# A change to a kernel

A Trainium2 kernel in Tile. Each change is traced through the code before it is run; then its result is given, and at the end why.

## The inputs

From the reference program:

~~~python
D_MODEL = 1024
BATCH = 1
SEQ = 1024
DEPTH = 1
GRID_W = 64
CTX_LEN = 256
N_MIXERS = 2
RMS_EPS = 1e-6
S5_GROUP = 16
S5_GROUPS = D_MODEL // S5_GROUP
S5_STATE = 64
S5_DT_MIN = 1e-3
S5_DT_MAX = 1e-1
SSD_EXPAND = 2
SSD_D_INNER = SSD_EXPAND * D_MODEL
SSD_HEAD_DIM = 64
SSD_HEADS = SSD_D_INNER // SSD_HEAD_DIM
SSD_GROUPS = 8
SSD_STATE = 128
SSD_CONV = 5
SSD_CHUNK = 128
SSD_CONV_CH = SSD_D_INNER + 2 * SSD_GROUPS * SSD_STATE
SSD_PROJ = SSD_D_INNER + SSD_CONV_CH + 2 * SSD_HEADS
SSD_DT_MIN = 1e-3
SSD_DT_MAX = 1e-1
N_EXPERTS = 16
N_EXPERT_GROUPS = 4
EXPERTS_PER_GROUP = N_EXPERTS // N_EXPERT_GROUPS
TOP_K = 2
D_EXPERT = 512
F32 = jnp.float32
kernel_name = 'hybrid_s5_ssd_moe_prefix_dit'
~~~

The reference program's inputs, by name, type and shape:

~~~text
x: float32 [1, 1024, 1024]
c: float32 [1, 1024]
ctx: float32 [1, 256, 1024]
c_ctx: float32 [1024]
mod_w: float32 [1, 1024, 6144]
mod_b: float32 [1, 6144]
norm1_g: float32 [1, 1024]
norm2_g: float32 [1, 1024]
final_g: float32 [1024]
s5_lam_re: float32 [1, 2, 64, 64]
s5_lam_im: float32 [1, 2, 64, 64]
s5_log_dt: float32 [1, 2, 64]
s5_b_re: float32 [1, 64, 64, 16]
s5_b_im: float32 [1, 64, 64, 16]
s5_c_re: float32 [1, 64, 16, 64]
s5_c_im: float32 [1, 64, 16, 64]
s5_d: float32 [1, 1024]
s5_glu_w: float32 [1, 1024, 2048]
s5_glu_b: float32 [1, 2048]
ssd_in_w: float32 [0, 1024, 6208]
ssd_conv_w: float32 [0, 5, 4096]
ssd_conv_b: float32 [0, 4096]
ssd_dt_bias: float32 [0, 2, 32]
ssd_a_log: float32 [0, 2, 32]
ssd_d: float32 [0, 32]
ssd_norm_g: float32 [0, 2048]
ssd_out_w: float32 [0, 2048, 1024]
router_w: float32 [1024, 16]
router_b: float32 [16]
moe_w1: float32 [1, 16, 1024, 512]
moe_w3: float32 [1, 16, 1024, 512]
moe_w2: float32 [1, 16, 512, 1024]
~~~

## The kernel

This version passes the check below. Parts that the changes do not touch are left out, as marked.

~~~python
import math
from contextlib import ExitStack
import concourse.bass as bass
import concourse.tile as tile
from concourse import mybir
from concourse._compat import with_exitstack
F32 = mybir.dt.float32
F16 = mybir.dt.float16
I32 = mybir.dt.int32
AF = mybir.ActivationFunctionType
ALU = mybir.AluOpType
PSUM = bass.MemoryType.PSUM
DRAM = bass.MemoryType.DRAM
P = 128
D = 1024
NG = 64
T = 8
NB = 8
NBATCH = NG // NB
CH = 128
CC = 32
CS = CC + CH
NE = 16
FE = 512
MAGIC = 12582912.0
TWO_PI = 2.0 * math.pi
WS = 64.0
ORDER = ("C X H Ra MB MO SX T1 GT E LX Y W",
         "U Rb C X H TG T0 K GTR Y MM",
         "GLO C X H Rc MB MO SX T1 GT E LX Y W",
         "U C X H TG T0 K Y MM")
F0 = 4
FB = (2, 3, 3)
EPS = 1e-6
def _split(v, bits):
    m, e = math.frexp(v)
    s = 2.0 ** bits
    return math.ldexp(round(m * s) / s, e)
@with_exitstack
def hybrid_kernel(ctx, tc, x, xu, ctxs, cc, mod_w, mod_b, mbn, n2g, fg, lam_re, lam_im, log_dt,
                  b_ri, c_ri, d_rep, glu_w, glu_b, router_w, router_b, w1, w3, w2, out):
    nc = tc.nc
    V, S, G, PE = nc.vector, nc.scalar, nc.gpsimd, nc.tensor
    def tt(o, a, b, op, eng=None):
        (eng or V).tensor_tensor(out=o, in0=a, in1=b, op=op)
    def ts(o, a, s1, s2, op0, op1=None, eng=None):
        if op1 is None:
            (eng or V).tensor_scalar(o, a, s1, None, op0=op0)
        else:
            (eng or V).tensor_scalar(o, a, s1, s2, op0=op0, op1=op1)
    def stt(o, a, s, b, op0, op1):
        V.scalar_tensor_tensor(out=o, in0=a, scalar=s, in1=b, op0=op0, op1=op1)
    def rsqrt(pool, o, v, n, w, nm):
        it = pool.tile([P, w], I32, tag="rsi", name=f"rsi{nm}")
        a = pool.tile([P, w], F32, tag="rsa", name=f"rsa{nm}")
        ts(it[:n], v.bitcast(I32), 1, None, ALU.arith_shift_right)
        ts(it[:n], it[:n], -1.0, 1597463007.0, ALU.mult, ALU.add)
        y = it[:n].bitcast(F32)
        for i in range(3):
            tt(a[:n], y, y, ALU.mult)
            stt(a[:n], a[:n], -0.5, v, ALU.mult, ALU.mult)
            d = o if i == 2 else y
            stt(d, a[:n], 1.5, y, ALU.add, ALU.mult)
    def bc(ap, dims):
        return bass.AP(tensor=ap.tensor, offset=ap.offset, ap=[list(ap.ap[0])] + dims)
    ctx.enter_context(tc.manual_schedule())
    dr = ctx.enter_context(tc.tile_pool(name="dr", bufs=1, space=DRAM))
    cp = ctx.enter_context(tc.tile_pool(name="cp", bufs=1))
    rawp = ctx.enter_context(tc.tile_pool(name="rawp", bufs=1))
    rawt = [rawp.tile([P, 2048], F32, name=f"raw{i}") for i in range(4)]
    nld = [0]
    def ld(name):
        nld[0] += 1
        return rawt[(nld[0] - 1) % 4]
    ident = cp.tile([P, P], F32, name="ident")
    ii = cp.tile([P, P], I32, name="ii")
    G.iota(ii, pattern=[[1, P]], base=0, channel_multiplier=-1)
    ts(ident, ii, 0.0, None, ALU.is_equal)
    tri = cp.tile([P, P], F16, name="tri")
    ts(tri, ii, 0.0, None, ALU.is_gt)
    ones = cp.tile([P, P], F16, name="ones")
    V.memset(ones, 1.0)
    lst = cp.tile([P, P], I32, name="lst")
    dst = cp.tile([P, P], I32, name="dst")
    nei = cp.tile([P, NE], I32, name="nei")
    nki = cp.tile([P, NE], I32, name="nki")
    jsel = [cp.tile([P, P], F32, name=f"jsel{i}") for i in range(2)]
    modd = dr.tile([2, 6 * D], F32, name="modd")
    TW = D + 2
    tokd = dr.tile([D, TW], F32, name="tokd")
    x1d = dr.tile([D + P, D], F32, name="x1d")
    gstack = ExitStack()
    gtp = gstack.enter_context(tc.tile_pool(name="gtp", bufs=1))
    gT = [gtp.tile([P, NBATCH, 2, 4, CH], F16, name=f"gT{i}") for i in range(2)]
    with ExitStack() as sx:
        mp = sx.enter_context(tc.tile_pool(name="mp", bufs=1))
        px = sx.enter_context(tc.tile_pool(name="px", bufs=2, space=PSUM))
        pm_ = sx.enter_context(tc.tile_pool(name="pm", bufs=1, space=PSUM))
        pz = sx.enter_context(tc.tile_pool(name="pz", bufs=2, space=PSUM))
        pyy = sx.enter_context(tc.tile_pool(name="pyy", bufs=1, space=PSUM))
        def mbank(name):
            return pz.tile([P, 512], F32, tag="m", name=name)
        bb = mp.tile([P, NG, 2, 16], F32, name="bb")
        cr = mp.tile([P, NG, 2, 16], F32, name="cr")
        wg = [mp.tile([P, T, NG], F32, name=f"wg{i}") for i in range(3)]
        wy = [mp.tile([P, T, NG], F32, name=f"wy{i}") for i in range(2)]
        m8 = mp.tile([P, NG], F32, name="m8")
        f8 = mp.tile([P, NG], F32, name="f8")
        gs = mp.tile([P, 4, NG], F32, name="gs")
        rr = mp.tile([P, CS], F32, name="rr")
        dk = mp.tile([P, 16, 16], F32, name="dk")
        ij = mp.tile([P, CS], F32, name="ij")
        hpi = mp.tile([P, 1], F32, name="hpi")
        sc = mp.tile([P, 8, 32], F32, name="sc")
        G.memset(sc[:, :, 2:], 0.0)
        bpads = [mp.tile([P, 4, 2, 32], F32, name=f"bpad{i}") for i in range(3)]
        NX = 2 + D // P
        def mod_load(part, kb):
            wt = ld(f"mw{part}_{kb}")
            nc.sync.dma_start(wt, mod_w[kb * P:(kb + 1) * P, part * 2048:(part + 1) * 2048])
            return wt
        def mod_mm(part, kb, wt, pm):
            for j in range(4):
                PE.matmul(pm[32 * j:32 * j + 32, :], sc[:, kb, :], wt[:, j * 512:(j + 1) * 512],
                          start=(kb == 0), stop=(kb == 7), tile_position=(0, 32 * j))
        def mod_bias(part):
            bt = rawp.tile([P, 512], F32, tag="mb", bufs=1, name=f"mb{part}")
            st["mb", part] = bt
            for j in range(4):
                nc.sync.dma_start(bt[32 * j:32 * j + 32, :],
                                  bass.AP(tensor=mod_b.tensor, offset=mod_b.offset + part * 2048 + j * 512, ap=[[0, 32], [1, 512]]))
        def mod_out(part, pm):
            bt = st.pop(("mb", part))
            tt(bt, pm, bt, ALU.add)
            for j in range(4):
                o0 = part * 2048 + j * 512
                nc.sync.dma_start(modd[0:1, o0:o0 + 512], bt[32 * j:32 * j + 1, :])
        with tc.tile_pool(name="dp", bufs=1) as dp:
            cnt = [0]
            def tmp(n=NG):
                cnt[0] += 1
                return dp.tile([P, n], F32, name=f"dt{cnt[0]}")
            lr, li, ldt = tmp(), tmp(), tmp()
            ccs = dp.tile([P, 8, 2], F32, name="ccs")
            dre = dp.tile([P, 16], F32, name="dre")
            em = dp.tile([P, 16], F32, name="em")
            mbt = mp.tile([P, 24], F32, name="mbt")
# ... lines 148 to 153 left out
            br = dp.tile([P, NG, 2, 16], F32, name="br")
# ... lines 155 to 160 left out
            xst = [dp.tile([P, 2, D], F32, name="xst")]
# ... lines 162 to 169 left out
            pm0 = pm_.tile([P, 512], F32, tag="pm", name="pm0")
            for kb in range(4):
                mod_mm(0, kb, cw[kb], pm0)
                cw.append(mod_load(0, kb + 4))
            G.iota(ij, pattern=[[1, CS]], base=0, channel_multiplier=0, allow_small_or_imprecise_dtypes=True)
            pi_ = dp.tile([P, 1], I32, name="pi_")
            G.iota(pi_, pattern=[[1, 1]], base=0, channel_multiplier=1)
            for bp in bpads:
                G.memset(bp, 0.0)
            def pcolf(op, v):
                a = dp.tile([P, 1], I32, name=f"pi{op}{v}")
                b = mp.tile([P, 1], F32, name=f"pf{op}{v}")
                ts(a, pi_, v, None, op)
                V.tensor_copy(b, a)
                return b
            mc, mg = mp.tile([P, 16], F32, name="mc"), mp.tile([P, 8], F32, name="mg")
            p7, p15 = pcolf(ALU.bitwise_and, 7), pcolf(ALU.bitwise_and, 15)
# ... lines 187 to 191 left out
            def vexp(o, y, n):
                k, r, p, yc = tmp(n), tmp(n), tmp(n), tmp(n)
                ki = dp.tile([P, n], I32, name=f"ki{cnt[0]}")
# ... lines 195 to 210 left out
            vexp(me, ee, 2 * NG)
            V.tensor_copy(m8, me[:, NG:])
            mag = me[:, :NG]
            th, k, r = tmp(), tmp(), tmp()
# ... lines 215 to 236 left out
            pw = [dp.tile([P, 9, NG], F32, name=f"pw{i}") for i in range(2)]
# ... lines 238 to 248 left out
            v1, v2 = tmp(4 * NG), tmp(4 * NG)
            def power(lo, n):
                m = lo - 1
                w = n * NG
                xr, xi = pw[0][:, 1:1 + n], pw[1][:, 1:1 + n]
# ... lines 254 to 258 left out
                tt(a2, xi, bi_, ALU.mult)
                tt(pw[0][:, lo:lo + n], a1, a2, ALU.subtract)
                tt(a1, xr, bi_, ALU.mult)
                tt(a2, xi, br_, ALU.mult)
                tt(pw[1][:, lo:lo + n], a1, a2, ALU.add)
            tt(t1, lr, lr, ALU.mult)
            tt(t2, li, li, ALU.mult)
# ... lines 266 to 276 left out
            def b16(a):
                return bc(a, [[1, NG], [0, 16]])
            power(2, 1)
            power(3, 2)
            power(5, 4)
            F, B_ = slice(0, 64), slice(64, 128)
            for i in range(2):
                sg = -1.0 if i else 1.0
                S.activation(wg[i][F], pw[i][F, 7::-1], AF.Copy)
                S.activation(wg[i][B_], pw[i][B_, 0:8], AF.Copy)
# ... lines 287 to 289 left out
            u1 = dp.tile([P, NG, 16], F32, name="u1")
            u2 = dp.tile([P, NG, 16], F32, name="u2")
# ... lines 292 to 297 left out
            acc = mp.tile([P, NX], F32, name="acc")
            def stat(q):
                for i in range(2):
                    S.activation(xst[q][:, i], xst[q][:, i], AF.Square, accum_out=acc[:, 2 * q + i:2 * q + i + 1])
# ... lines 302 to 306 left out
        wk = sx.enter_context(tc.tile_pool(name="wk", bufs=1))
        NQ = NG // 4
        st = {}
        def load_x(Q):
            xq = wk.tile([P, 4, CS], F32, tag="xq", bufs=2, name=f"xq{Q}")
            nc.sync.dma_start(xq, xu[Q].rearrange("p (g c) -> p g c", g=4))
            st["x", Q] = xq
        def b1(a, ri, g0):
            return bc(a[:, g0, ri], [[32, 4], [0, T], [1, 16]])
        def wb(a, g0):
            return bc(a[:, 0, g0:g0 + 1], [[1, 4], [NG, T], [0, 16]])
        def tab_g(Q, eng):
            pr = [wk.tile([P, 4, T * 16], F32, tag=f"G{i}", name=f"G{Q}_{i}") for i in range(4)]
            for i, (ri, w) in enumerate(((0, 0), (1, 2), (0, 1), (1, 0))):
                tt(pr[i].rearrange("p g (s k) -> p g s k", k=16), b1(bb, ri, 4 * Q), wb(wg[w], 4 * Q), ALU.mult, eng)
            st["pr", Q] = pr
        def tab_y(Q, ri, eng):
            if ri == 0:
                st["Y", Q] = wk.tile([P, 4, 2, 10, 16], F32, tag="Y", bufs=4, name=f"Y{Q}")
            ye = st["Y", Q]
            ya = wk.tile([P, 4, T, 16], F32, tag="ya", name=f"ya{Q}_{ri}")
            tt(ya, b1(cr, 0, 4 * Q), wb(wy[ri], 4 * Q), ALU.mult, eng)
            tt(ye[:, :, ri, 1:9], b1(cr, 1, 4 * Q), wb(wy[1 - ri], 4 * Q), ALU.mult, eng)
            tt(ye[:, :, ri, 1:9], ya, ye[:, :, ri, 1:9], ALU.subtract if ri else ALU.add, eng)
        def edges(Q):
            ye, bp = st["Y", Q], bpads[Q % 3]
            for ri in range(2):
                S.activation(ye[:, :, ri, 0::9], bc(cr[:, 4 * Q, ri], [[32, 4], [0, 2], [1, 16]]), AF.Copy, scale=-1.0 if ri else 1.0)
            for d in range(2):
                hs = slice(64 * d, 64 * d + 64)
                S.activation(bp[hs, :, :, 16 * d:16 * d + 16], bb[hs, 4 * Q:4 * Q + 4], AF.Copy)
        def prep_gt(Q):
            pr = st.pop(("pr", Q))
            gt = wk.tile([P, 4, 2, P], F32, tag="GT", bufs=2, name=f"GT{Q}")
            for ri in range(2):
                pb = mbank(f"pgt{Q}_{ri}")
                for i in range(4):
                    for a in range(2):
                        PE.matmul(pb[:, i * P:(i + 1) * P], pr[2 * ri + a][:, i], ident, is_transpose=True,
                                  start=(a == 0), stop=(a == 1))
                S.activation(gt[:, :, ri], pb.rearrange("p (g m) -> p g m", g=4), AF.Copy)
            st["GT", Q] = gt
        def mtiles(Q):
            st["M", Q] = wk.tile([P, 4, P], F32, tag="M", bufs=3, name=f"M{Q}")
        def prep_k(Q):
            ye, bp = st["Y", Q], bpads[Q % 3]
            ks = wk.tile([P, 160], F32, tag="ks", name=f"ks{Q}")
# ... lines 354 to 364 left out
            Kd = dr.tile([4, 2, 16, 160], F32, name=f"Kd{Q}")
            Ld = dr.tile([16, 4, 15, 16], F32, name=f"Ld{Q}")
            Md = dr.tile([T, 64, P], F32, name=f"Md{Q}")
# ... lines 368 to 370 left out
            nc.sync.dma_start(Md.rearrange("s q m -> q s m"),
                              bass.AP(tensor=Ld.tensor, offset=Ld.offset + 7 * 16, ap=[[240, 64], [-16, T], [1, P]]))
            if ("M", Q) not in st:
                mtiles(Q)
            nc.sync.dma_start(st["M", Q], Md.rearrange("s (k g) m -> (s k) g m", g=4))
        def rot_t(b):
            sn = wk.tile([P, 8, 2, CS], F32, tag="sn", bufs=2, name=f"sn{b}")
            co = wk.tile([P, 8, CS], F32, tag="co", bufs=2, name=f"co{b}")
            st["rot", b] = sn, co
        def rot_a(b):
            if ("rot", b) not in st:
                rot_t(b)
            sn, co = st["rot", b]
            for g in range(8):
                S.activation(sn[:, g, 0], ij, AF.Identity, scale=f8[:, 8 * b + g:8 * b + g + 1])
        def rot_b(b):
            sn, co = st["rot", b]
            return [lambda: ts(co, sn[:, :, 0], MAGIC, None, ALU.add),
                    lambda: stt(sn[:, :, 0], co, -MAGIC, sn[:, :, 0], ALU.add, ALU.subtract)]
        def rot_c(b):
            sn, co = st["rot", b]
            S.activation(co, sn[:, :, 0], AF.Abs)
            S.activation(sn[:, :, 1], sn[:, :, 0], AF.Sin, scale=TWO_PI)
            S.activation(sn[:, :, 0], sn[:, :, 0], AF.Sin, scale=-TWO_PI)
            S.activation(co, co, AF.Sin, scale=-TWO_PI, bias=hpi)
        RS = {0: rot_a, 2: rot_b, 3: rot_c}
        def scale_x(Q):
            xq = st["x", Q]
            tt(xq, xq, bc(rr, [[0, 4], [1, CS]]), ALU.mult, G)
        def prep_u(Q):
            g0 = 4 * Q
            xq = st.pop(("x", Q))
            u = wk.tile([P, 4, CC + CS], F32, tag="U", bufs=3, name=f"U{Q}")
            for i in range(4):
                S.activation(u[:, i, CC:CS], xq[:, i, CC:], AF.Identity,
                             scale=gs[:, 1, g0 + i:g0 + i + 1], bias=gs[:, 0, g0 + i:g0 + i + 1])
            uc = wk.tile([P, 4, CC], F32, tag="uc", name=f"uc{Q}")
            st["U", Q] = u
            def ctx_scale():
                tt(uc, xq[:, :, 0:CC], bc(gs[:, 3, g0:g0 + 1], [[1, 4], [0, CC]]), ALU.mult)
            def ctx_shift():
                tt(bc(u, [[CC + CS, 4], [CS, 2], [1, CC]]), bc(uc, [[CC, 4], [0, 2], [1, CC]]),
                   bc(gs[:, 2, g0:g0 + 1], [[1, 4], [0, 2], [0, CC]]), ALU.add)
            return [ctx_scale, ctx_shift]
        def x_mm(n):
            Q, h = divmod(n, 2)
            gt, u = st["GT", Q], st["U", Q]
            xb = px.tile([P, 2, 512], F32, tag="x", name=f"xb{n}")
            for i in range(2):
                gl = 2 * h + i
                for ri in range(2):
                    o = xb[:, i, ri * CS:(ri + 1) * CS]
                    PE.matmul(o[0:64], gt[:, gl, ri, 0:64], u[:, gl, 0:CS], start=True, stop=True, tile_position=(0, 0))
                    PE.matmul(o[64:128], gt[:, gl, ri, 64:128], u[:, gl, CS + CC - 1:CC - 1:-1],
                              start=True, stop=True, tile_position=(0, 64))
            st["X", n] = xb[:, :, :2 * CS].rearrange("p i (r c) -> p i r c", r=2)
        def chain(n, fills):
            lo = CC - 1
            a = n + 1 if n + 1 < 2 * NQ else None
            z = n if n >= 0 else None
            def tabs(m):
                sn, co = st["rot", m // 4]
                return sn, co, 2 * (m % 4)
            def scan(k):
                if a is not None:
                    ri, i = divmod(k, 2)
                    V.tensor_tensor_scan(xa[:, i, ri], bc(m8[:, 2 * a + i:2 * a + i + 1], [[0, CS]]), xa[:, i, ri], 0.0,
                                         op0=ALU.mult, op1=ALU.add)
            if a is not None:
                xa = st["X", a]
                sna, coa, ga = tabs(a)
                r2 = wk.tile([P, 2, 2, CS], F32, tag="r2", name=f"r2_{a}")
                tt(r2, xa[:, :, ::-1], sna[:, ga:ga + 2], ALU.mult)
                tt(xa, xa, bc(coa[:, ga], [[CS, 2], [0, 2], [1, CS]]), ALU.mult)
            if z is not None:
                sv = st.pop(("X", z))[:, :, :, lo:lo + CH]
                snz, coz, gz = tabs(z)
                hq = wk.tile([P, 2, 2, CH], F32, tag="hq", bufs=2, name=f"hq{z}")
                q2 = wk.tile([P, 2, 2, CH], F32, tag="q2", name=f"q2_{z}")
                tt(q2, sv[:, :, ::-1], snz[:, gz:gz + 2, ::-1, lo:lo + CH], ALU.mult)
            if a is not None:
                tt(xa, xa, r2, ALU.add)
            if z is not None:
                tt(hq, sv, bc(coz[:, gz, lo:], [[CS, 2], [0, 2], [1, CH]]), ALU.mult)
            scan(0)
            if z is not None:
                tt(hq, hq, q2, ALU.add)
                st["hq", z] = hq
            scan(1)
            if fills:
                fills.pop(0)()
            scan(2)
            if fills:
                fills.pop(0)()
            scan(3)
            while fills:
                fills.pop(0)()
        def hcopy(n):
            hq = st.pop(("hq", n))
            hf = wk.tile([P, 2, 2, CH], F32, tag="hf", bufs=1, name=f"hf{n}")
            S.activation(hf[0:64], hq[0:64], AF.Copy)
            S.activation(hf[64:128], hq[64:128, :, :, ::-1], AF.Copy)
            st["hf", n] = hf
        def y_mm(n):
            Q, h = divmod(n, 2)
            b, gb = Q // 2, 4 * (Q % 2) + 2 * h
            hf, u, ye, mt_ = st.pop(("hf", n)), st["U", Q], st["Y", Q], st["M", Q]
            yb = pyy.tile([P, 512], F32, tag="y", name=f"y{n}")
            for i in range(2):
                yo = yb[:, i * P:(i + 1) * P]
                PE.matmul(yo, u[:, 2 * h + i, CC:CS], mt_[:, 2 * h + i], start=True, stop=False)
                for ri in range(2):
                    PE.matmul(yo, hf[:, i, ri], ye[:, 2 * h + i, ri, 1:9].rearrange("p t k -> p (t k)"),
                              start=False, stop=(ri == 1))
            if n % 4 == 0:
                st["gx"] = wk.tile([P, T, P], F32, tag="gx", name=f"gx{b}")
            gx = st["gx"]
            S.activation(gx[:, :, gb * 16:(gb + 2) * 16].rearrange("p t (g k) -> p g t k", k=16),
                         yb[:, :256].rearrange("p (g t k) -> p g t k", g=2, t=T), AF.Gelu_apprx_tanh)
        def g_tr(b):
            gx = st["gx"]
            for q in range(2):
                pb = mbank(f"pgx{b}_{q}")
                for i in range(4):
                    PE.transpose(pb[:, i * P:(i + 1) * P], gx[:, 4 * q + i], ident)
                pv = pb.rearrange("p (t c) -> p t c", t=4)
                S.activation(gT[q][:, b, 0], pv, AF.Copy)
                st["pgx", b, q] = pv
        def g_lo(b):
            return [lambda q=q: tt(gT[q][:, b, 1], st.pop(("pgx", b, q)), gT[q][:, b, 0], ALU.subtract) for q in range(2)]
        for Q in range(2):
            load_x(Q)
        mtiles(0)
        ee_ = wk.tile([P, 2, 8, 16], F32, tag="gx", name="ee_")
# ... lines 505 to 528 left out
        rn = mp.tile([P, NX], F32, name="rn")
        rsqrt(mp, rn, acc, P, NX, "x")
        rm = wk.tile([P, NX, 16], F32, tag="uc", name="rm")
        tt(rm, bc(rn, [[1, NX], [0, 16]]), bc(mc, [[0, NX], [1, 16]]), ALU.mult)
        pr_ = mbank("prr")
        PE.matmul(pr_[:, :CS], es_.rearrange("p s k -> p (s k)"), rm.rearrange("p j c -> p (j c)"), start=True, stop=True)
        V.tensor_copy(rr, pr_[:, :CS])
        rot_c(0)
        scale_x(0)
        mod_mm(0, 7, cw[7], pm0)
        m0 = rawp.tile([P, 512], F32, tag="mb", bufs=1, name="m0")
# ... lines 540 to 543 left out
        gv = mp.tile([P, 2, 2, 8], F32, name="gv")
# ... lines 545 to 547 left out
        gm_ = wk.tile([P, 32, 8], F32, tag="ya", name="gm_")
        tt(gm_, bc(gv, [[1, 32], [0, 8]]), bc(mg, [[0, 32], [1, 8]]), ALU.mult)
        pg = mbank("pg")
        PE.matmul(pg[:, :4 * NG], ek.rearrange("p s k -> p (s k)"), gm_.rearrange("p v g -> p (v g)"), start=True, stop=True)
        V.tensor_copy(gs.rearrange("p v g -> p (v g)"), pg[:, :4 * NG])
        for f in prep_u(0):
            f()
        x_mm(0)
        scale_x(1)
        load_x(2)
        wts_ = [mod_load(1, i) for i in range(2)]
        edges(1)
        prep_gt(1)
        prep_k(1)
        fills = []
        def task(k, n):
            h, Q = n % 2, n // 2
            b = n // 4 + 1
            if k == "C" and n < 2 * NQ:
                chain(n, fills)
            elif k == "X" and n < 2 * NQ - 2:
                x_mm(n + 2)
            elif k == "H" and 0 < n <= 2 * NQ:
                hcopy(n - 1)
            elif k == "Y" and 0 < n <= 2 * NQ:
                y_mm(n - 1)
            elif k in ("Ra", "Rb", "Rc") and n >= 0 and b < NBATCH:
                fills.extend({"Ra": rot_a, "Rb": rot_b, "Rc": rot_c}[k](b) or [])
            elif k == "MB" and Q in (3, 7):
                mod_bias(1 + Q // 4)
            elif k == "MO" and Q in (4, 8):
                mod_out(Q // 4, pmx[0])
            elif k == "SX" and 1 < Q + 2 < NQ:
                scale_x(Q + 2)
            elif k == "TG" and Q + 3 < NQ:
                tab_g(Q + 3, G)
            elif k == "T0" and Q + 3 < NQ:
                tab_y(Q + 3, 0, G)
            elif k == "T1" and Q + 2 < NQ:
                tab_y(Q + 2, 1, G)
            elif k == "K" and n > 0 and Q + 2 < NQ:
                prep_k(Q + 2)
            elif k == "GT" and Q + 2 < NQ:
                prep_gt(Q + 2)
            elif k == "E" and Q + 2 < NQ:
                edges(Q + 2)
            elif k == "U" and Q + 2 < NQ:
                fills.extend(prep_u(Q + 2))
            elif k == "LX" and Q + 3 < NQ:
                load_x(Q + 3)
            elif k == "GTR" and n >= 5:
                g_tr(n // 4 - 1)
            elif k == "GLO" and n >= 6:
                fills.extend(g_lo((n - 1) // 4 - 1))
            elif k == "W" and 0 <= Q + 1 < 8 and h == 0:
                if Q < 8 and Q % 4 == 0:
                    pmx[0] = pm_.tile([P, 512], F32, tag="pm", name=f"pm{1 + Q // 4}")
                if Q < 7:
                    wts_.extend(mod_load(1 + (Q + 1) // 4, 2 * ((Q + 1) % 4) + i) for i in range(2))
            elif k == "MM" and 0 <= Q < 8:
                for i in range(2):
                    mod_mm(1 + Q // 4, 2 * (Q % 4) + i, wts_.pop(0), pmx[0])
        pmx = [None]
        for n in range(-1, 2 * NQ + 2):
            for k in ORDER[n % 4].split():
                task(k, n)
        for f in g_lo(NQ // 2 - 1):
            f()
    pieces = [(nm, hf) for nm in ("w1", "w3", "w2") for hf in range(2)]
    srcs = {"w1": (w1, 8), "w3": (w3, 8), "w2": (w2, 4)}
    def load_raw(e, i, eng=None):
        nm, hf = pieces[i]
        src, kb = srcs[nm]
        k2 = kb // 2
        (eng or nc.sync).dma_start(rawt[i].rearrange("p (k f) -> p k f", k=k2),
                          src[e, hf * k2 * P:(hf + 1) * k2 * P].rearrange("(k p) f -> p k f", p=P))
# ... lines 624 to 626 left out
    def w8(a, k):
        return a.rearrange("p (k f) -> p k f", k=k)
    W = [{}, {}]
    for nm, t_ in (("w1", gT[0]), ("w3", gT[1])):
        fl = t_.rearrange("p b h t c -> p (b h t c)")
        W[0][nm] = [w8(fl[:, i * 4096:(i + 1) * 4096], 8) for i in range(2)]
    def split(e, i, q, pool=False):
        nm, hf = pieces[i]
        o = hf * 2048 + q * 1024
        hi, lo = [a.rearrange("p k f -> p (k f)")[:, o:o + 1024] for a in W[e % 2][nm]]
        rw_ = rawt[i][:, q * 1024:(q + 1) * 1024]
        S.activation(hi, rw_, AF.Copy, scale=WS)
        if pool:
            ts(rw_, rw_, WS, None, ALU.mult, eng=G)
            tt(lo, rw_, hi, ALU.subtract, G)
        else:
            stt(lo, rw_, WS, hi, ALU.mult, ALU.subtract)
    with ExitStack() as sx:
        gwp = sx.enter_context(tc.tile_pool(name="gwp", bufs=1))
        gp = sx.enter_context(tc.tile_pool(name="gp", bufs=1))
        gl2 = sx.enter_context(tc.tile_pool(name="gl2", bufs=2))
        pzz = sx.enter_context(tc.tile_pool(name="pzz", bufs=2, space=PSUM))
        pmm = sx.enter_context(tc.tile_pool(name="pmm", bufs=3, space=PSUM))
        pac = sx.enter_context(tc.tile_pool(name="pac", bufs=1, space=PSUM))
        def mbank(name):
            return pmm.tile([P, 512], F32, tag="m", name=name)
        raws = {}
        def glu_load(h, j):
            raws[h, j] = ld(f"graw{h}_{j}")
            nc.sync.dma_start(raws[h, j].rearrange("p (k f) -> p k f", k=2), glu_w[h, 2 * j:2 * j + 2].rearrange("k p f -> p k f"))
        for j in range(4):
            glu_load(0, j)
        def brow(name, src, off, n=D, pool=None, tag=None):
            t_ = (pool or gp).tile([P, n], F32, name=name, **({"tag": tag} if tag else {}))
            nc.sync.dma_start(t_, bass.AP(tensor=src.tensor, offset=src.offset + off, ap=[[0, P], [1, n]]))
            return t_
        hold = {}
        def load_xr(t):
            xr = gl2.tile([P, D], F32, tag="xr", name=f"xr{t}")
            nc.sync.dma_start(xr, xv_[t])
            hold["x", t] = xr
        gw = [[gwp.tile([P, 8, 2, 512], F16, name=f"gw{h}_{i}") for i in range(2)] for h in range(2)]
        def glu_split(h, kb):
            r_ = raws[h, kb // 2].rearrange("p (k i f) -> p k i f", k=2, i=2)[:, kb % 2]
            hi, lo = gw[h][0][:, kb], gw[h][1][:, kb]
            S.activation(hi, r_, AF.Copy, scale=WS)
            stt(lo, r_, WS, hi, ALU.mult, ALU.subtract)
        g1r = brow("g1r", modd, 2 * D)
        gbr = brow("gbr", glu_b, 0, 2 * D)
        load_xr(0)
        rt = sx.enter_context(tc.tile_pool(name="rt", bufs=1))
        nt = [0]
        def rtile(shape, dt=F32):
            nt[0] += 1
            return rt.tile([P] + shape, dt, name=f"rt{nt[0]}")
        def red(o, a, op):
            V.tensor_reduce(out=o, in_=a, axis=mybir.AxisListType.X, op=op)
# ... lines 684 to 710 left out
        pls = pac.tile([P, 512], F32, tag="acc", name="plst")
        def route_a(a, b):
            w = b - a
            r = slice(a, b)
            def v(t_, dims):
                return bc(t_[:, a], dims)
            tt(sel[:, r].rearrange("p t g e -> p t (g e)"), sall[:, r], bc(rbr, [[0, w], [1, NE]]), ALU.add)
            tt(pr[:, r, :, 0:3], sel[:, r, :, 0:3], sel[:, r, :, 1:4], ALU.add)
# ... lines 719 to 755 left out
        def route_b(a, b):
            w, r = b - a, slice(a, b)
            pp = mbank(f"ppos{a}")
            ppv = pp[:, :w * NE]
            hold["pos", a] = ppv
            PE.matmul(ppv, tri, mk[:, r].rearrange("p t g e -> p (t g e)"), start=True, stop=False)
            PE.matmul(ppv, ones, cm[:, r].rearrange("p t e -> p (t e)"), start=False, stop=True)
        def route_c(a, b):
            w, r, ppv = b - a, slice(a, b), hold.pop(("pos", a))
            def v(t_, dims):
                return bc(t_[:, a], dims)
            tt(pos[:, r], ppv.rearrange("p (t g e) -> p t g e", t=w, g=4), bc(ebase, [[0, w], [4, 4], [1, 4]]), ALU.add)
            tt(pt4[:, r], v(pos, [[16, w], [1, 4], [4, 4]]), v(goh, [[4, w], [0, 4], [1, 4]]), ALU.mult)
# ... lines 769 to 777 left out
            for t in range(a, b):
                for j in range(2):
                    oh = [rt.tile([P, P], F16, tag=f"oh{i}", bufs=12, name=f"oh{t}_{j}_{i}") for i in range(2)]
# ... lines 781 to 783 left out
        def route_d(a, b):
            for t in range(a, b):
                for j in range(2):
                    oh = hold.pop(("oh", t, j))
                    PE.matmul(pls[:, :P], oh[0], oh[1], start=(t == 0 and j == 0), stop=(t == T - 1 and j == 1))
        def z_mm(t, hs, hooks={}, k0=0, k1=8):
            if k0 == 0:
                for h in hs:
                    hold["z", t, h] = pzz.tile([P, 2, 512], F32, tag="z", name=f"z{t}_{h}")
            gt = gT[t // 4]
            for kb in range(k0, k1):
                if kb in hooks:
                    hooks[kb]()
                for h in hs:
                    zz = hold["z", t, h]
                    for a, w in ((0, 0), (0, 1), (1, 0)):
                        for i in range(2):
                            PE.matmul(zz[:, i], gt[:, kb, a, t % 4], gw[h][w][:, kb, i],
                                      start=(kb == 0 and a == 0 and w == 0), stop=(kb == 7 and a == 1))
        def z_post(t, h):
            zz = hold.pop(("z", t, h))
            hs = slice(h * 512, h * 512 + 512)
            y = gl2.tile([P, 512], F32, tag="y", name=f"y{t}_{h}")
            sg = gl2.tile([P, 512], F32, tag="sg", name=f"sg{t}_{h}")
# ... lines 808 to 814 left out
            if h == 0:
                hold["s", t] = gl2.tile([P, 4], F32, tag="s1", name=f"s1_{t}")
            S.activation(y, xr[:, hs], AF.Square, accum_out=hold["s", t][:, h:h + 1])
        def norm2(t):
            xr, s1 = hold["x", t], hold.pop(("s", t))
            nc.sync.dma_start(x1v[t], xr)
            tt(s1[:, 2:3], s1[:, 0:1], s1[:, 1:2], ALU.add)
            ts(s1[:, 2:3], s1[:, 2:3], 1.0 / D, EPS, ALU.mult, ALU.add)
            rsqrt(gl2, s1[:, 3:4], s1[:, 2:3], P, 1, f"n{t}")
            hold["r", t] = s1[:, 3:4]
        def tokens(t, eng=V):
            xr, s2 = hold["x", t], hold["r", t]
            hn = gl2.tile([P, D], F32, tag="hn", name=f"hn{t}")
            if eng is V:
                stt(hn, xr, s2, sc2r, ALU.mult, ALU.mult)
            else:
                ts(hn, xr, s2, None, ALU.mult, eng=eng)
                tt(hn, hn, sc2r, ALU.mult, eng)
            tt(hn, hn, sh2r, ALU.add, eng)
            hl = gl2.tile([P, 2, D], F16, tag="hl", bufs=1, name=f"hl{t}")
# ... lines 835 to 837 left out
        def xtr(t):
            xr = hold["x", t]
            hT = gl2.tile([P, 8, P], F32, tag="hT", bufs=1, name=f"hT{t}")
            for q in range(2):
                pb = mbank(f"phn{t}_{q}")
                for i in range(4):
                    kb = 4 * q + i
                    PE.transpose(pb[:, i * P:(i + 1) * P], xr[:, kb * P:(kb + 1) * P], ident)
                S.activation(hT[:, 4 * q:4 * q + 4], pb.rearrange("p (k c) -> p k c", k=4), AF.Copy)
            hold["hT", t] = hT
        def logits(t):
            hT = hold.pop(("hT", t))
            pl = mbank(f"pl{t}")
            for kb in range(8):
                PE.matmul(pl[:, :NE], hT[:, kb], rw[:, kb], start=(kb == 0), stop=(kb == 7))
            lt = gl2.tile([P, NE], F32, tag="lt", name=f"lt{t}")
            stt(lt, pl[:, :NE], hold["r", t], hold["cb"], ALU.mult, ALU.add)
            S.activation(sall[:, t], lt, AF.Sigmoid)
        def rc_a():
            stt(sc2r, sc2r, 1.0, n2r, ALU.add, ALU.mult)
            onef = gp.tile([1, P], F32, name="onef")
            hold["onef"] = onef
            V.memset(onef, 1.0)
            pv_ = mbank("psv")
            for i, r_ in enumerate((sc2r, sh2r)):
                for kb in range(8):
                    PE.matmul(pv_[:, 8 * i + kb:8 * i + kb + 1], r_[0:1, kb * P:(kb + 1) * P], onef[:, 0:1], start=(i == 0 and kb == 0), stop=(i == 1 and kb == 7))
            svT = gp.tile([P, 2, 8], F32, name="svT")
            hold["svT"] = svT
            V.tensor_copy(svT.rearrange("p i k -> p (i k)"), pv_[:, :16])
        def rc_b():
            pc_ = mbank("pcr")
            for kb in range(8):
                PE.matmul(pc_[:1, :NE], hold["svT"][:, 1, kb:kb + 1], rw[:, kb], start=(kb == 0), stop=(kb == 7))
            hold["c1"] = gp.tile([1, NE], F32, name="c1")
            V.tensor_copy(hold["c1"], pc_[:1, :NE])
            tt(rw, rw, bc(hold["svT"], [[1, 8], [0, NE]]), ALU.mult)
        def rc_c():
            pc2 = mbank("pcr2")
            PE.matmul(pc2[:, :NE], hold["onef"], hold["c1"], start=True, stop=True)
            hold["cb"] = gp.tile([P, NE], F32, name="cb")
            V.tensor_copy(hold["cb"], pc2[:, :NE])
# ... lines 880 to 891 left out
        rbr = gp.tile([P, NE], F32, name="rbr")
        nc.sync.dma_start(rbr, bass.AP(tensor=router_b.tensor, offset=router_b.offset, ap=[[0, P], [1, NE]]))
        rw = gp.tile([P, 8, NE], F32, name="rw")
        nc.sync.dma_start(rw, router_w)
        zr = gl2.tile([P, D], F32, tag="hn", name="zr")
# ... lines 897 to 911 left out
        for t in range(2, T):
# ... lines 913 to 923 left out
            if t == 7:
                tokens(t - 1, G)
                z_mm(t, z1, {2: lambda: logits(t - 1), 6: lambda: route_d(0, 6)}, 2, 8)
            else:
                z_mm(t, z1, {2: lambda: logits(t - 1)})
            hold.pop(("x", t - 1))
            if t == 2:
                for i in range(4):
# ... lines 932 to 934 left out
            if t == 6:
                route_a(0, 6)
            elif t < T - 1:
                tokens(t)
            if t in (4, 5):
# ... lines 940 to 969 left out
    with ExitStack() as sx:
        wts = sx.enter_context(tc.tile_pool(name="wts", bufs=1))
        raw2 = sx.enter_context(tc.tile_pool(name="raw2", bufs=1))
        ec = sx.enter_context(tc.tile_pool(name="ec", bufs=1))
        es = sx.enter_context(tc.tile_pool(name="es", bufs=1))
        ew = sx.enter_context(tc.tile_pool(name="ew", bufs=2))
        psz = sx.enter_context(tc.tile_pool(name="psz", bufs=3, space=PSUM))
        pst = sx.enter_context(tc.tile_pool(name="pst", bufs=3, space=PSUM))
        psy = sx.enter_context(tc.tile_pool(name="psy", bufs=1, space=PSUM))
        identh = ec.tile([P, P], F16, name="identh")
        V.tensor_copy(identh, ident)
        g2r = ec.tile([P, D], F32, name="g2r")
        nc.sync.dma_start(g2r, bass.AP(tensor=modd.tensor, offset=modd.offset + 5 * D, ap=[[0, P], [1, D]]))
        ts(g2r, g2r, 1.0 / WS, None, ALU.mult)
        for i in range(2):
            rawt.append(raw2.tile([P, 2048], F32, name=f"raw{4 + i}"))
        W[0]["w2"] = [wts.tile([P, 4, D], F16, name=f"w2{i}_0") for i in range(2)]
        for nm in ("w1", "w3", "w2"):
            W[1][nm] = [wts.tile([P, srcs[nm][1], 4096 // srcs[nm][1]], F16, name=f"{nm}{i}_1") for i in range(2)]
        TK = [es.tile([P, TW], F32, name=f"tk0_{s}") for s in range(3)]
        TT_ = [[es.tile([P, 8, P], F16, name=f"tT{i}_{s}") for i in range(2)] for s in range(2)]
        PY = [psy.tile([P, 512], F32, name=f"py{h}") for h in range(2)]
        for h in range(2):
            V.memset(PY[h], 0.0)
        PG = [es.tile([P, 1], F32, name=f"pg{i}") for i in range(2)]
        PD = [es.tile([P, 1], I32, name=f"pd{i}") for i in range(2)]
        YT = [es.tile([P, D], F32, name=f"yt{i}") for i in range(2)]
        HW_ = [es.tile([P, 4, P], F16, name=f"hw{i}") for i in range(2)]
        for i in range(2):
            G.memset(HW_[i], 0.0)
        pad = es.tile([P, 1], I32, name="pad")
        G.iota(pad, pattern=[[1, 1]], base=D, channel_multiplier=1)
        SPL = ((0, 0), (0, 1), (1, 0))
        def gather(tk, col):
            G.indirect_dma_start(out=tk, out_offset=None, in_=tokd, in_offset=bass.IndirectOffsetOnAxis(ap=col, axis=0))
        def tr(tk, tT, tag, half=(0, 1)):
            th = tk[:, :D].bitcast(F16)
            for i in half:
                pb = pst.tile([P, 8, P], F16, tag="t", name=f"pt{tag}_{i}")
                for kb in range(8):
                    PE.transpose(pb[:, kb], th[:, i * D + kb * P:i * D + (kb + 1) * P], identh)
                S.activation(tT[i], pb, AF.Copy)
        def ts_tile(e, tT, tag, fill, mid):
            w = W[e % 2]
            z1 = psz.tile([P, 512], F32, tag="z", name=f"z1{tag}")
            for kb in range(8):
                for n, (a, b) in enumerate(SPL):
                    PE.matmul(z1, tT[a][:, kb], w["w1"][b][:, kb], start=(kb == 0 and n == 0), stop=(kb == 7 and n == 2))
            fill(F0 if e == 0 else 6)
            sl_ = ew.tile([P, 512], F32, tag="sl", name=f"sl{tag}")
            S.activation(sl_, z1, AF.Silu, scale=1.0 / WS)
            hh = [ew.tile([P, 4, P], F16, tag=f"hh{i}", name=f"hh{i}_{tag}") for i in range(2)]
            h32 = ew.tile([P, 512], F32, tag="h32", name=f"h32{tag}")
            for q in range(2):
                qs = slice(256 * q, 256 * q + 256)
                z3 = psz.tile([P, 512], F32, tag="z", name=f"z3{tag}_{q}")
                for kb in range(8):
                    for n, (a, b) in enumerate(SPL):
                        PE.matmul(z3[:, :256], tT[a][:, kb], w["w3"][b][:, kb, qs], start=(kb == 0 and n == 0), stop=(kb == 7 and n == 2))
                fill(1)
                stt(h32[:, qs], z3[:, :256], 1.0 / WS, sl_[:, qs], ALU.mult, ALU.mult)
            for q in range(2):
                pb = pst.tile([P, 512], F32, tag="t", name=f"ph{tag}_{q}")
# ... lines 1033 to 1038 left out
                mid(q)
            return hh
        def ws_tile(e, tT, tag, fill, mid):
            N = 64
            w = W[e % 2]
            hh = HW_
            for fb in range(4):
                pb = psz.tile([P, 512], F32, tag="z", name=f"zw{tag}_{fb}")
                for i, nm in enumerate(("w1", "w3")):
                    for kb in range(8):
                        for n, (a, b) in enumerate(SPL):
                            PE.matmul(pb[:, i * P:i * P + N], w[nm][a][:, kb, fb * P:(fb + 1) * P], tT[b][:, kb, :N],
                                      start=(kb == 0 and n == 0), stop=(kb == 7 and n == 2))
                fill(2)
                sl_ = ew.tile([P, 512], F32, tag="sl", name=f"sl{tag}_{fb}")
                S.activation(sl_[:, :N], pb[:, :N], AF.Silu, scale=1.0 / WS)
                h32 = ew.tile([P, 512], F32, tag="h32", name=f"h32{tag}_{fb}")
# ... lines 1056 to 1059 left out
            mid(1)
            return hh
        def s2(e, hh, half):
            w = W[e % 2]["w2"]
            for fb in range(4):
                for a, b in SPL:
                    for h in range(2):
                        PE.matmul(PY[h], hh[a][:, fb], w[b][:, fb, h * 512:(h + 1) * 512],
                                  start=(fb == 0 and a == 0 and b == 0), stop=(fb == 3 and a == 1))
                if fb == 1:
                    half()
        nyt = [0]
        def evac(gate, dcol):
            nyt[0] += 1
            yt = YT[nyt[0] % 2]
            for h in range(2):
                hs = slice(h * 512, (h + 1) * 512)
                stt(yt[:, hs], PY[h], gate, g2r[:, hs], ALU.mult, ALU.mult)
            G.indirect_dma_start(out=x1d, out_offset=bass.IndirectOffsetOnAxis(ap=dcol, axis=0), in_=yt, in_offset=None,
                                 compute_op=ALU.add)
        def gsel(o, tk, jc, tag):
            g = ew.tile([P, 1], F32, tag="g", name=f"g{tag}")
            tt(g, tk[:, D:D + 1], jc[0], ALU.mult)
            stt(o, tk[:, D + 1:D + 2], jc[1], g, ALU.mult, ALU.add)
        def jcols(c):
            return [jsel[i][:, c:c + 1] for i in range(2)]
        def arm(e, k):
            pend = [(i, q) for i in range(6) for q in range(2)] if e + 1 < NE else []
            def fill(n):
                for _ in range(min(n, len(pend))):
                    i, q = pend.pop(0)
                    split(e + 1, i, q)
                    if q == 1 and e + 2 < NE:
                        load_raw(e + 2, i)
            def nxt(q):
                if e + 1 < NE:
                    tr(TK[(e + 1) % 3], TT_[(e + 1) % 2], f"{e}k{k}", (q,))
# ... lines 1097 to 1099 left out
            if k == 0:
# ... lines 1101 to 1104 left out
                nxt(1)
                return
            tk, tT, tkn = TK[e % 3], TT_[e % 2], None
            def more(j):
                tk_ = ew.tile([P, TW], F32, tag="tk1", bufs=1, name=f"tk{j}_{e}k{k}")
                gather(tk_, lst[:, 8 * e + j:8 * e + j + 1])
                return tk_
            if len(tiles) > 1:
                tkn = more(1)
            for j, kind in enumerate(tiles):
# ... lines 1115 to 1117 left out
                gate = PG[e % 2] if last else ew.tile([P, 1], F32, tag="gt", name=f"gt{tag}")
                gsel(gate, tk, jcols(8 * e + j), tag)
                if last:
                    V.tensor_copy(PD[e % 2], dcol)
                hh = (ws_tile if kind == "w" else ts_tile)(e, tT, tag, fill, nxt if last else lambda q: None)
                if not last:
                    tTn = [ew.tile([P, 8, P], F16, tag=f"tU{i}", bufs=1, name=f"tU{i}{tag}") for i in range(2)]
                s2(e, hh, (lambda: None) if last else lambda: tr(tkn, tTn, tag + "t"))
                if not last:
                    fill(3)
                    evac(gate, dcol)
                if not last:
                    tk, tT = tkn, tTn
                    if j + 2 < len(tiles):
                        tkn = more(j + 2)
            fill(12)
            if k == 7:
# ... lines 1135 to 1137 left out
                with tc.For_i(3 * P, nes[e], P) as r0:
                    tg = f"{e}k{k}n"
                    cidx = ew.tile([P, 1], I32, tag="cidx", name=f"cidx{e}")
                    V.tensor_copy(cidx, lst[:, bass.ds(r0 // P + e * 8, 1)])
                    didx = ew.tile([P, 1], I32, tag="didx", name=f"didx{e}")
                    V.tensor_copy(didx, dst[:, bass.ds(r0 // P + e * 8, 1)])
                    jc = [ew.tile([P, 1], F32, tag=f"jc{i}", name=f"jc{i}_{e}") for i in range(2)]
                    for i in range(2):
                        V.tensor_copy(jc[i], jsel[i][:, bass.ds(r0 // P + e * 8, 1)])
                    tk2 = ew.tile([P, TW], F32, tag="tk1", bufs=1, name=f"tk2_{e}")
                    gather(tk2, cidx)
                    gate = ew.tile([P, 1], F32, tag="gt", name=f"gt{tg}")
                    gsel(gate, tk2, jc, tg)
                    tT2 = [ew.tile([P, 8, P], F16, tag=f"tU{i}", bufs=1, name=f"tV{i}{e}") for i in range(2)]
# ... lines 1152 to 1168 left out
        _, rvs = nc.values_load_multi_w_load_instructions(nki[0:1, 0:NE], min_val=0, max_val=7)
        _, nes = nc.values_load_multi_w_load_instructions(nei[0:1, 0:NE], min_val=0, max_val=D)
# ... lines 1171 to 1177 left out
    with tc.tile_pool(name="fin", bufs=2) as fp, tc.tile_pool(name="finc", bufs=1) as fc:
        fgr = fc.tile([P, D], F32, name="fgr")
# ... lines 1180 to 1182 left out
        for t in range(T):
            x1s.append(fp.tile([P, D], F32, tag="x1", bufs=T, name=f"x1_{t}"))
            (nc.sync if t % 2 else nc.scalar).dma_start(x1s[t], x1v[t])
        t0 = 0
        for n in FB:
            s1_ = fp.tile([P, n], F32, tag=f"s1{n}", name=f"fs{t0}")
            s2_ = fp.tile([P, n], F32, tag=f"s2{n}", name=f"f2{t0}")
            for i in range(n):
                jk = fp.tile([P, D], F32, tag="jk", name=f"jk{t0}_{i}")
# ... lines 1192 to 1199 left out
def layout(inputs):
    import numpy as np
    a = {k: np.asarray(v) for k, v in inputs.items()}
    def ri(re, im, pat):
        return np.ascontiguousarray(np.stack([re.transpose(pat), im.transpose(pat)], axis=2))
    r = {}
    r['x'] = a['x'].reshape(CH, T * D)
    r['xu'] = np.concatenate([a[k].reshape(n, T, 16, 4, 16).transpose(2, 1, 4, 3, 0) for k, n in (('ctx', CC), ('x', CH))],
                             axis=-1).reshape(16, P, 4 * CS)
    r['ctxs'] = a['ctx'].reshape(CC, T * D)
    r['cc'] = np.stack([a['c'].reshape(8, P).T, a['c_ctx'].reshape(8, P).T], axis=2)
# ... lines 1211 to 1228 left out
    r['w2'] = a['moe_w2'][0]
    return {k: np.ascontiguousarray(v) for k, v in r.items()}
def kernel(**inputs):
    import numpy as _np
# ... lines 1233 to 1238 left out
    for name, a in layout(inputs).items():
        arrays[f"in_{name}_dram"] = a
        args.append(nc.dram_tensor(f"in_{name}_dram", a.shape, _mybir.dt.from_np(a.dtype), kind="ExternalInput").ap())
    args.append(nc.dram_tensor("out_0_dram", (D, D), F32, kind="ExternalOutput").ap())
    with _tile.TileContext(nc) as tc:
        hybrid_kernel(tc, *args)
    r = _run(nc, [arrays], core_ids=[0])
    return _np.asarray(r.results[0]["out_0_dram"]).reshape(1, D, D)
~~~

## The check

Each version is built for the chip and then run in the instruction-level simulator with its race detector on. The run must end, and the outputs must be finite and agree with the reference within bounds. A version can fail by a data race, a semaphore race, a deadlock, NaN or inf, wrong values, a read of memory that it has not written, or a refusal by the build. The simulator fills memory that was never written with NaN and refuses most reads of bytes that still belong to an earlier tile. Tile gives a tile its slot at its first write; tiles of one tag take their slots in the order in which the code first writes them, while other ready work may be reordered; a deadlock over slots is found when the kernel is built.

## Change 1, to the kernel above

~~~diff
--- before.py
+++ after.py
@@ -94,7 +94,7 @@
     gT = [gtp.tile([P, NBATCH, 2, 4, CH], F16, name=f"gT{i}") for i in range(2)]
     with ExitStack() as sx:
         mp = sx.enter_context(tc.tile_pool(name="mp", bufs=1))
-        px = sx.enter_context(tc.tile_pool(name="px", bufs=2, space=PSUM))
+        px = sx.enter_context(tc.tile_pool(name="px", bufs=4, space=PSUM))
         pm_ = sx.enter_context(tc.tile_pool(name="pm", bufs=1, space=PSUM))
         pz = sx.enter_context(tc.tile_pool(name="pz", bufs=2, space=PSUM))
         pyy = sx.enter_context(tc.tile_pool(name="pyy", bufs=1, space=PSUM))
@@ -415,54 +415,47 @@
         def x_mm(n):
             Q, h = divmod(n, 2)
             gt, u = st["GT", Q], st["U", Q]
-            xb = px.tile([P, 2, 512], F32, tag="x", name=f"xb{n}")
+            xb = [px.tile([P, 512], F32, tag="x", name=f"xb{n}_{i}") for i in range(2)]
             for i in range(2):
                 gl = 2 * h + i
                 for ri in range(2):
-                    o = xb[:, i, ri * CS:(ri + 1) * CS]
+                    o = xb[i][:, ri * CS:(ri + 1) * CS]
                     PE.matmul(o[0:64], gt[:, gl, ri, 0:64], u[:, gl, 0:CS], start=True, stop=True, tile_position=(0, 0))
                     PE.matmul(o[64:128], gt[:, gl, ri, 64:128], u[:, gl, CS + CC - 1:CC - 1:-1],
                               start=True, stop=True, tile_position=(0, 64))
-            st["X", n] = xb[:, :, :2 * CS].rearrange("p i (r c) -> p i r c", r=2)
-        def chain(n, fills):
+            st["X", n] = [b_[:, :2 * CS].rearrange("p (r c) -> p r c", r=2) for b_ in xb]
+        def tabs(m, i):
+            sn, co = st["rot", m // 4]
+            return sn[:, 2 * (m % 4) + i], co[:, 2 * (m % 4) + i]
+        def chain(z, fills):
+            a = z + 1
             lo = CC - 1
-            a = n + 1 if n + 1 < 2 * NQ else None
-            z = n if n >= 0 else None
-            def tabs(m):
-                sn, co = st["rot", m // 4]
-                return sn, co, 2 * (m % 4)
-            def scan(k):
-                if a is not None:
-                    ri, i = divmod(k, 2)
-                    V.tensor_tensor_scan(xa[:, i, ri], bc(m8[:, 2 * a + i:2 * a + i + 1], [[0, CS]]), xa[:, i, ri], 0.0,
-                                         op0=ALU.mult, op1=ALU.add)
-            if a is not None:
-                xa = st["X", a]
-                sna, coa, ga = tabs(a)
-                r2 = wk.tile([P, 2, 2, CS], F32, tag="r2", name=f"r2_{a}")
-                tt(r2, xa[:, :, ::-1], sna[:, ga:ga + 2], ALU.mult)
-                tt(xa, xa, bc(coa[:, ga], [[CS, 2], [0, 2], [1, CS]]), ALU.mult)
-            if z is not None:
-                sv = st.pop(("X", z))[:, :, :, lo:lo + CH]
-                snz, coz, gz = tabs(z)
+            hi_ = range(2)
+            if z >= 0:
                 hq = wk.tile([P, 2, 2, CH], F32, tag="hq", bufs=2, name=f"hq{z}")
                 q2 = wk.tile([P, 2, 2, CH], F32, tag="q2", name=f"q2_{z}")
-                tt(q2, sv[:, :, ::-1], snz[:, gz:gz + 2, ::-1, lo:lo + CH], ALU.mult)
-            if a is not None:
-                tt(xa, xa, r2, ALU.add)
-            if z is not None:
-                tt(hq, sv, bc(coz[:, gz, lo:], [[CS, 2], [0, 2], [1, CH]]), ALU.mult)
-            scan(0)
-            if z is not None:
+                sv = [x_[:, :, lo:lo + CH] for x_ in st.pop(("X", z))]
+                for i in hi_:
+                    tt(q2[:, i], sv[i][:, ::-1], tabs(z, i)[0][:, ::-1, lo:lo + CH], ALU.mult)
+                for i in hi_:
+                    tt(hq[:, i], sv[i], bc(tabs(z, i)[1][:, lo:], [[0, 2], [1, CH]]), ALU.mult)
+            if a < 2 * NQ:
+                xa = st["X", a]
+                r2 = wk.tile([P, 2, 2, CS], F32, tag="r2", name=f"r2_{a}")
+                tt(r2[:, 0], xa[0][:, ::-1], tabs(a, 0)[0], ALU.mult)
+            if z >= 0:
                 tt(hq, hq, q2, ALU.add)
                 st["hq", z] = hq
-            scan(1)
-            if fills:
-                fills.pop(0)()
-            scan(2)
-            if fills:
-                fills.pop(0)()
-            scan(3)
+            if a < 2 * NQ:
+                tt(r2[:, 1], xa[1][:, ::-1], tabs(a, 1)[0], ALU.mult)
+                for i in hi_:
+                    tt(xa[i], xa[i], bc(tabs(a, i)[1], [[0, 2], [1, CS]]), ALU.mult)
+                for i in hi_:
+                    tt(xa[i], xa[i], r2[:, i], ALU.add)
+                for ri in range(2):
+                    for i in hi_:
+                        V.tensor_tensor_scan(xa[i][:, ri], bc(m8[:, 2 * a + i:2 * a + i + 1], [[0, CS]]), xa[i][:, ri], 0.0,
+                                             op0=ALU.mult, op1=ALU.add)
             while fills:
                 fills.pop(0)()
         def hcopy(n):
@@ -567,8 +560,8 @@
                 chain(n, fills)
             elif k == "X" and n < 2 * NQ - 2:
                 x_mm(n + 2)
-            elif k == "H" and 0 < n <= 2 * NQ:
-                hcopy(n - 1)
+            elif k == "H" and 0 <= n < 2 * NQ:
+                hcopy(n)
             elif k == "Y" and 0 < n <= 2 * NQ:
                 y_mm(n - 1)
             elif k in ("Ra", "Rb", "Rc") and n >= 0 and b < NBATCH:
~~~

### Trace

1. The diff, hunk by hunk.
 - `px` goes from `bufs=2` to `bufs=4`.
 - `x_mm`: one `[P, 2, 512]` tile becomes two `[P, 512]` tiles of tag `x`; `st["X", n]` becomes a list of two APs.
 - `chain`: the closure `tabs` becomes `tabs(m, i)`; whole-pair operations on PSUM are cut per bank; z's reads of PSUM come first, then a's; the scans run in one block and all `fills` run at the end. It touches tags `hq`, `q2`, `r2`.
 - `task`: `H` now calls `hcopy(n)` for `0 <= n < 2 * NQ`, not `hcopy(n - 1)`. It touches tags `hq` and `hf`. `Y` stays at `y_mm(n - 1)`.

2. PSUM space. F32 512 is 2048 bytes, one bank. Before: `px` 2 x 2 = 4 banks, `pm` 1, `pz` 2, `pyy` 1, in all 8. After: `px` 4 x 1 = 4, the rest the same, 8 in all. The PSUM page of the Trainium skill gives 8 banks per partition, so this fits exactly. Each `x` tile uses 2 x CS = 320 columns, within its bank.

3. Ring of `x`. `x_mm(0)` takes slots 0 and 1. At n=-1, `C` handles a=0, then `X` is `x_mm(1)`: slots 2, 3. At n=0, `chain(0)` reads X0 last (z=0) and a=1 works on slots 2, 3; then `x_mm(2)` takes slots 0, 1. A middle trip n=10: z=10, a=11, then `x_mm(12)` reuses the slots of 10. Last: `x_mm(31)` at n=29; chain(31) has z=31 and a=32, which `a < 2 * NQ` excludes. In every string of `ORDER`, `C` stands before `X`. The release precedes the reuse in program order.

4. Are the values of `chain` the same? For z, `sv[i][:, ::-1]` reverses ri; `tabs(z, i)[0]` is `sn[:, g]`, shape [P, 2, CS], reversed and cut at `lo:lo + CH` = 31:159, giving [P, 2, 128], which equals `q2[:, i]`. `bc(tabs(z, i)[1][:, lo:], [[0, 2], [1, CH]])` keeps the offset of column 31 and repeats over ri. For a, r2 is formed from `xa` before either product overwrites it: `r2[:, 0]` and `r2[:, 1]` both precede `tt(xa[i], ...)`. The scans use the same `m8` column, 2a+i. One tensor input at most is in PSUM in each instruction (`sn`, `co`, `r2`, `m8` are in SBUF), as the PSUM page asks of VectorE. Arithmetic agrees.

5. Could the moved fills arrive late? `rot_b` closures enter at `Rb` before `C` of n%4=1 and are run by the end of that chain; `Rc` runs at n%4=2. `prep_u` closures write `u` of Q+2 in chain n=2Q+1; its first reader is `x_mm(2Q+4)` at n=2Q+2. `GLO` closures run at n%4=2 before the later `GT` takes `m` banks. All keep their order.

6. Is `hq` ready for the moved `H`? `st["hq", z] = hq` is set in `C` of trip n, and `H` follows `C` in all four strings, so `hcopy(n)` finds its key. n=0 makes hf0, n=31 makes hf31; at n=32 only `Y` remains, with `y_mm(31)`. Dictionary keys close.

7. Slot of `hf`: `hf = wk.tile([P, 2, 2, CH], F32, tag="hf", bufs=1, ...)`. One slot. Before, trip n did `hcopy(n-1)` and then `y_mm(n-1)`: write, then last read, within a trip. Now trip n does `H` = `hcopy(n)`, whose first `S.activation(hf[0:64], ...)` needs the slot, and only afterwards `Y` = `y_mm(n-1)`, whose matmuls are the readers of hf{n-1}. Trip 0: hf0 takes the slot, `0 < n` skips `Y`. Trip 1: hf1's write comes while hf0 still has its only reader, `y_mm(0)`, ahead in the code. Write and reader are in the wrong order for one slot on every trip from 1 to 31.

8. Does that close into a cycle? If instructions are taken strictly as written, which `tc.manual_schedule()` suggests but the printed code does not define, trip 1 stops at once: hf1 waits for a release behind it. If only each engine's own order holds, PE can go past ScalarE. Trip 1, string `"U Rb C X H TG T0 K GTR Y MM"`: ScalarE stands at `hcopy(1)`; PE goes on to `prep_k(2)`, then `y_mm(0)`, as g_tr needs n >= 5. With the `m` banks freed by the earlier ScalarE copies of `prep_gt(2)`, `y_mm(0)` could run and free hf0. So trip 1 alone is not a cycle in this weaker reading.

9. Trip 5, the weaker reading. `K` is `prep_k(4)`, then `GTR` is `g_tr(0)` with two `mbank` tiles, then `Y` is `y_mm(4)`. `pz` has two banks. If `prep_k` takes one, `g_tr`'s second bank waits for the evacuation of `prep_k`'s. If that evacuation is on ScalarE, it stands behind `hcopy(5)`, which waits for `y_mm(4)`, which stands on PE behind `g_tr`: a cycle. prep_k is partly left out, so its bank count and evacuating engine are not known here. The trip-4 string with `GT` before `Y` takes two banks already evacuated before `H`, so that trip does not close the cycle by itself.

10. Could it be a race rather than a wait? Tile tracks release of hf{n-1} by all its accessors, so the new write would wait for PE rather than overtake it. Stale or overwritten values do not follow.

11. Weighing. Banks, ring `x`, arithmetic and keys hold. The one fault is `hf`: a single slot asked for by `hcopy(n)` before the reader `y_mm(n-1)` of its holder is issued. It bites certainly if the written order is kept and probably at trip 5 if only engine order is kept; it escapes only if PE is let past every such point. The forecast is a deadlock over the slot, found at the build.

Verdict before the run: it deadlocks (chance of passing: 14 in 100).

### Result

The version deadlocked.

~~~text
DeadlockException: Deadlock detected!
Tile hf5_1125 (needed by I-1126, InstActivation from kernel.py::464) is waiting for a slot of tag 'hf' of pool 'wk' (bufs=1); all of that tag's slots are held by hf4_1032.
Tile pgx0_1_1176 (needed by I-1177, InstMatmult from kernel.py::488) is waiting for a slot of tag 'm' of pool 'pz' (bufs=2); all of that tag's slots are held by pgx0_0_1170, pk4_1142.
Tile G6_0_1322 (needed by I-1326, InstTensorTensor from kernel.py::45) is waiting for a slot of tag 'G0' of pool 'wk' (bufs=1); all of that tag's slots are held by G5_0_1128.
If the tiles on a line above must be live at the same time, raise bufs= for their tag or give some of them another tag.
  line 1236, in kernel: with _tile.TileContext(nc) as tc:
~~~

## Trying a fix

Step 7 found the fault, and step 9 the trip: hf5 waits for hf4's only `hf` slot; pk4 and pgx0_0 fill tag `m` ahead of y_mm(4). The repair supplies a second `hf` slot; `hq` now needs only one, so the space is there.

~~~diff
--- before.py
+++ after.py
@@ -433,5 +433,5 @@
             hi_ = range(2)
             if z >= 0:
-                hq = wk.tile([P, 2, 2, CH], F32, tag="hq", bufs=2, name=f"hq{z}")
+                hq = wk.tile([P, 2, 2, CH], F32, tag="hq", bufs=1, name=f"hq{z}")
                 q2 = wk.tile([P, 2, 2, CH], F32, tag="q2", name=f"q2_{z}")
                 sv = [x_[:, :, lo:lo + CH] for x_ in st.pop(("X", z))]
@@ -461,5 +461,5 @@
         def hcopy(n):
             hq = st.pop(("hq", n))
-            hf = wk.tile([P, 2, 2, CH], F32, tag="hf", bufs=1, name=f"hf{n}")
+            hf = wk.tile([P, 2, 2, CH], F32, tag="hf", bufs=2, name=f"hf{n}")
             S.activation(hf[0:64], hq[0:64], AF.Copy)
             S.activation(hf[64:128], hq[64:128, :, :, ::-1], AF.Copy)
~~~

With two slots hf5 waits for `y_mm(3)`, issued in trip 4, so the wait points backward. Both tiles take 2048 bytes per partition, so moving one buffer from `hq` to `hf` leaves the total as it was. The new risk is the single `hq`: `chain(n + 1)` waits for `hcopy(n)`, which stands in trip n, again backward. A second fault hidden in left-out lines remains possible, but the printed rings all close. Chance of passing: 91 in 100.

The patched version passed the check.

The pass confirms that two `hf` slots with one `hq` slot break the cycle and fit the memory; the patched version was not run on a chip. It cures the fault and keeps the early `H`. It gives up an overlap: the write of `hq` in `chain(n + 1)` now waits for `hcopy(n)`. No run tested either hunk alone, so whether `hq` could stay at two is not proven.

## Why change 1 failed

A write that needs a slot must not stand ahead of the holder's last reader when that reader's engine first needs something behind the write. This follows from how Tile hands out slots and from each engine's queue order. Before the change, `hcopy(n - 1)` followed `y_mm(n - 2)`, issued one trip earlier, so one `hf` slot was enough.

On a chip. The build stops while the instructions are being ordered, so no program exists and nothing reaches a chip.

The trace in hindsight. The forecast was right. Step 7 decided it, and step 9 then gave the cycle at trip 5; it rested on left-out lines of `prep_k` and marked them so.

The result settles step 8's doubt: the build got past trip 1, so the strict reading, under which "trip 1 stops at once", did not hold, and step 7's wrong order alone does not stop each trip. It also settles that `prep_k(4)` holds one `m` bank at that point. The engine that evacuates that bank is not printed, so that this copy stands behind `hcopy(5)` on ScalarE is inferred from the message; the first copy of `g_tr(0)` is printed as an `S.activation` behind it, and `g_lo(0)` still reads the other bank in `chain(6)`.

The patched version leaves step 7's order of `H` and `Y` as it was and passes, so that order is harmless once a second slot exists.

To carry over. When a change moves a producer earlier, count the slots of its tile's tag and find the tile whose slot the new write takes. If that tile's last reader is not issued before the new write, follow what the reader's engine must get through first, such as the banks of another tag, and check that none of it waits behind the write.
